# A change to a kernel

A Trainium2 kernel in raw Bass. Each change is traced through the code before it is run; then its result is given, and at the end why.

## The inputs

From the reference program:

~~~python
D_MODEL = 1024
BATCH = 1
SEQ = 2048
DEPTH = 1
N_MIXERS = 4
BLOCK = 128
EPS = 1e-6
SB_HEADS = 16
SB_HEAD_DIM = D_MODEL // SB_HEADS
SB_WIDTH = SB_HEADS * SB_HEAD_DIM
GM_WIDTH = 2 * D_MODEL
GM_CHUNK = 128
GM_GROUPS = 16
CV_WIDTH = 2 * D_MODEL
CV_KERNEL = 31
FX_HEADS = 16
FX_HEAD_DIM = D_MODEL // FX_HEADS
FX_WIDTH = FX_HEADS * FX_HEAD_DIM
kernel_name = "hybrid_sb_gmlp_conv_fox_trunk"
_drawn_inputs = setup_inputs
def setup_inputs(seed: int = 0) -> dict:
    key = jax.random.key(seed)
    ks = iter(jax.random.split(key, 32))
    nA, nB, nC, nD = _layer_counts()
    f32 = jnp.float32
    def nrm(shape, scale):
        return jax.random.normal(next(ks), shape, f32) * scale
    def gain(n, width):
        return 1.0 + nrm((n, width), 0.02)
    d_in = D_MODEL ** -0.5
    return {
        "x": nrm((BATCH, SEQ, D_MODEL), 1.0),
        "a_norm": gain(nA, D_MODEL),
        "a_w_in": nrm((nA, D_MODEL, 4 * SB_WIDTH), d_in),
        "a_w_out": nrm((nA, SB_WIDTH, D_MODEL), SB_WIDTH ** -0.5),
        "b_norm": gain(nB, D_MODEL),
        "b_w_in": nrm((nB, D_MODEL, 3 * GM_WIDTH), d_in),
        "b_v_ln_g": gain(nB, GM_WIDTH),
        "b_v_ln_b": nrm((nB, GM_WIDTH), 0.02),
        "b_w_s": nrm((nB, GM_GROUPS, GM_CHUNK, GM_CHUNK), GM_CHUNK ** -0.5),
        "b_b_s": 1.0 + nrm((nB, GM_GROUPS, GM_CHUNK), 0.1),
        "b_w_out": nrm((nB, GM_WIDTH, D_MODEL), GM_WIDTH ** -0.5),
        "c_norm": gain(nC, D_MODEL),
        "c_w_in": nrm((nC, D_MODEL, 3 * CV_WIDTH), d_in),
        "c_conv_w": nrm((nC, CV_KERNEL, CV_WIDTH), CV_KERNEL ** -0.5),
        "c_conv_b": nrm((nC, CV_WIDTH), 0.02),
        "c_ln_g": gain(nC, CV_WIDTH),
        "c_ln_b": nrm((nC, CV_WIDTH), 0.02),
        "c_w_out": nrm((nC, CV_WIDTH, D_MODEL), CV_WIDTH ** -0.5),
        "d_norm": gain(nD, D_MODEL),
        "d_w_in": nrm((nD, D_MODEL, 4 * FX_WIDTH + FX_HEADS), d_in),
        "d_b_f": 3.0 + nrm((nD, FX_HEADS), 0.5),
        "d_w_out": nrm((nD, FX_WIDTH, D_MODEL), FX_WIDTH ** -0.5),
        "final_norm": 1.0 + nrm((D_MODEL,), 0.02),
    }
def setup_inputs(seed=0):
    import zlib
    import numpy as np
    out = dict(_drawn_inputs(seed))
    spreads = {}
    factors = {'a_norm': 4.658, 'final_norm': 2.825}
    for name, (base, spread) in spreads.items():
        noise = np.random.default_rng([zlib.crc32(name.encode()), seed]).standard_normal(out[name].shape)
        drawn = base * np.exp(spread * noise) if base else spread * noise
        out[name] = __import__('jax').numpy.asarray(drawn.astype(out[name].dtype))
    for name, factor in factors.items():
        out[name] = (out[name] * factor).astype(out[name].dtype)
    return out
~~~

## The kernel

This version passes the check below. Parts that the changes do not touch are left out, as marked.

~~~python
import concourse.bass as bass
from concourse import mybir
from contextlib import ExitStack
F32 = mybir.dt.float32
F32R = mybir.dt.float32r
BF16 = mybir.dt.bfloat16
ALU = mybir.AluOpType
ACT = mybir.ActivationFunctionType
P = 128
S = 2048
D = 1024
H = 16
DH = D // H
KT = D // P
NB = S // P
CH = 512
NC = S // CH
CB = CH // P
EPS = 1e-6
Z_SCALE = DH ** -0.5
F32_BYTES = 4
TILE = KT * P * F32_BYTES
HEAD = S * F32_BYTES
TOP = 229344
AT_W_HI = TOP - TILE
AT_W_LO = TOP - 2 * TILE
AT_KL = AT_W_LO - 3 * HEAD // NC
AT_KH = AT_KL - HEAD
# ... lines 29 to 34 stand in the diff
    return ap.bitcast(F32)
def pass_waits(eng, passed):
    eng.sem_inc(passed, 1)
def rms_chain(nc, dve, chain, count, mean_sq, root, recip, tmp):
    def link(ins):
        nonlocal count
        ins.then_inc(chain, 1)
        count = count + 1
        dve.wait_ge(chain, count)
    link(nc.vector.reciprocal(recip, root))
    link(nc.vector.tensor_tensor(tmp, recip, recip, ALU.mult))
    link(nc.vector.tensor_tensor(tmp, tmp, mean_sq, ALU.mult))
    link(nc.vector.tensor_scalar(tmp, tmp, -0.5, 1.5, ALU.mult, ALU.add))
    link(nc.vector.tensor_tensor(recip, recip, tmp, ALU.mult))
    return count
CHAIN = 5
def phase_norm_and_v(nc, x, xT, a_norm, w_v, w_qkg, v_dram, hT_hi, hT_lo, ident, raw, xT_row, s_tile, s_vout, s_zout,
                     tile0_hi, tile0_lo):
    with ExitStack() as ctx:
        def sb(name, shape, dt):
            return ctx.enter_context(nc.sbuf_tensor(name, shape, dt))
        def pb(name):
            return ctx.enter_context(nc.psum_tensor(name, [P, CH], F32))
        def sem(name):
            return ctx.enter_context(nc.semaphore(name))
        w_hi = sb("wv_hi", [P, KT, CH], F32R)
        w_lo = sb("wv_lo", [P, KT, CH], F32R)
        xt = place(nc, "xt", [P, 2, D], F32, AT_W_LO)
        norm_col = sb("a_norm_col", [P, KT], F32)
        junk = sb("square_junk", [P, D], BF16)
        stg_hi = [sb(f"stage_hi{p}", [P, KT, P], F32R) for p in range(2)]
        stg_lo = [sb(f"stage_lo{p}", [P, KT, P], F32R) for p in range(2)]
        vst = sb("v_stage", [P, 2, CH], F32)
        stat = sb("stat", [P, 2, 4], F32)
        scale = sb("token_scale", [P, NB], F32)
        zeros = sb("zeros", [DH // 2, D // (DH // 2)], F32)
# ... lines 71 to 73 left out
        s_norm = sem("norm_col_loaded")
        s_x = [sem(f"x_loaded{p}") for p in range(2)]
# ... lines 76 to 80 left out
        s_sumsq = sem("sum_squares_ready")
        s_mean = sem("mean_square_ready")
        s_root = sem("root_ready")
# ... lines 84 to 97 left out
        quarter = [slice(2 * q, 2 * q + 2) for q in range(QW)]
        spot = [raw[:, 0, :], raw[:, 1, :], raw[:, 0, :], xt[:, 1, :], raw[:, 1, :], raw[:, 0, :], xt[:, 0, :], xt[:, 1, :]]
        w_raw = [place_n.rearrange("p (k n) -> p k n", k=2) for place_n in spot]
        with nc.Block() as block:
            @block.sync
            def _(sp):
# ... lines 104 to 106 left out
                def load_x(s, p, first=False):
                    if not first:
                        sp.wait_ge(s_sumsq, s - 1)
                    sp.dma_start(xt[:, p, :], x[bass.ds(s * P, P), :]).then_inc(s_x[p], 16)
# ... lines 111 to 115 left out
                sp.dma_start(norm_col[:], a_norm).then_inc(s_norm, 16)
# ... lines 117 to 135 left out
                for n in (6, 7):
                    sp.wait_ge(s_sumsq, NB - 7 + n)
# ... lines 138 to 144 left out
            def _(pool):
# ... lines 146 to 149 left out
                with pool.Fori(0, NB // 2) as i:
                    for p in range(2):
                        pool.wait_ge(s_lo, 2 * i + p + 1)
                        pass_waits(pool, s_passed)
                        nc.gpsimd.tensor_copy(hT_lo[:, :, bass.ts(2 * i + p, P)], as_f32(stg_lo[p][:])).then_inc(s_keep_lo, 1)
            @block.scalar
            def _(act):
                def squares(s, p, first=False):
                    act.wait_ge(s_x[p], 8 * (s - p) + 16)
                    if not first:
                        act.wait_ge(s_sumsq, s)
                    nc.scalar.activation(junk[:], xt[:, p, :], ACT.Square,
                                         accum_out=stat[:, p, 0:1]).then_inc(s_sumsq, 1)
                    act.wait_ge(s_mean, s + 1)
                    nc.scalar.activation(stat[:, p, 2:3], stat[:, p, 1:2], ACT.Sqrt).then_inc(s_root, 1)
# ... lines 165 to 171 left out
                def evacuate(s, p, block_of_s, half, first=False):
# ... lines 173 to 177 left out
                    nc.scalar.activation(vst[:, p, :], vp[p][:], ACT.Copy,
                                         scale=scale[:, bass.ds(block_of_s, 1)]).then_inc(s_vst, 1)
# ... lines 180 to 211 left out
                with act.Fori(0, NB // 2 - 1) as i:
# ... lines 213 to 220 left out
            def _(dve):
                def statistics(s, p):
                    dve.wait_ge(s_sumsq, s + 1)
                    nc.vector.tensor_scalar(stat[:, p, 1:2], stat[:, p, 0:1], 1.0 / D, EPS, ALU.mult, ALU.add).then_inc(s_mean, 1)
                    dve.wait_ge(s_root, s + 1)
                    rms_chain(nc, dve, s_chain, CHAIN * s, stat[:, p, 1:2], stat[:, p, 2:3], scale[:, bass.ds(s, 1)], stat[:, p, 3:4])
                def normed(s, p):
                    dve.wait_ge(s_xT[p], 8 * (s - p) + 16)
                    block = xT_row[:, p, :].rearrange("p (k t) -> p k t", k=KT)
                    nc.vector.tensor_tensor(block, block, norm_col[:].unsqueeze(2).to_broadcast([P, KT, P]),
                                            ALU.mult).then_inc(s_xn, 1)
                def stage_lo(s, p, first=False):
                    if not first:
# ... lines 234 to 237 left out
                def keep_hi(s, p):
                    nc.vector.tensor_copy(hT_hi[:, :, bass.ds(s * P, P)], as_f32(stg_hi[p][:])).then_inc(s_keep_hi, 1)
# ... lines 240 to 243 left out
                dve.wait_ge(s_norm, 16)
# ... lines 245 to 264 left out
                with dve.Fori(2, NB // 2 - 1) as i:
# ... lines 266 to 276 left out
                def reload(s, p, cols):
                    dve.wait_ge(s_v, s - 1)
                    nc.vector.tensor_copy(stg_hi[p][:], as_f32(hT_hi[:, :, cols]))
                    nc.vector.tensor_copy(stg_lo[p][:], as_f32(hT_lo[:, :, cols])).then_inc(s_stage, 1)
                dve.wait_ge(s_keep_hi, NB)
                dve.wait_ge(s_keep_lo, NB)
                reload(NB, 0, slice(0, P))
                for n in range(QW, 2 * QW):
# ... lines 285 to 294 stand in the diff
                nc.vector.tensor_tensor(tile0_lo[:], raw[:, 0, :].rearrange("p (k n) -> p k n", k=KT),
                                        as_f32(tile0_hi[:]), ALU.subtract)
            @block.tensor
            def _(pe):
                def products(p, ks):
                    for k in ks:
                        for n, (a, b) in enumerate(((stg_hi, w_hi), (stg_hi, w_lo), (stg_lo, w_hi))):
                            last = nc.tensor.matmul(vp[p][:], a[p][:, k, :], b[:, k, :],
                                                    start=(k == 0 and n == 0), stop=(k == KT - 1 and n == 2))
                    return last
                def project(s, p, staged, count, leaves=False, arrives=False):
                    pe.wait_ge(staged, count)
                    pe.wait_ge(s_vst, s - 1)
                    for q in range(QW):
                        if arrives:
                            pe.wait_ge(s_wlo, QW + q + 1)
                        last = products(p, range(2 * q, 2 * q + 2))
                        if leaves and q < QW - 1:
                            last.then_inc(s_wused, 1)
                    last.then_inc(s_v, 1)
                for q in range(QW):
                    pe.wait_ge(s_wlo, q + 1)
                    for p in range(2):
                        if q == 0:
                            pe.wait_ge(s_lo, p + 1)
                        last = products(p, range(2 * q, 2 * q + 2))
                        if q == QW - 1:
                            last.then_inc(s_v, 1)
                with pe.Fori(1, NB // 2 - 1) as i:
# ... lines 324 to 331 left out
                for b in range(NB):
                    turned = nc.tensor.transpose(sp_row[b // CB][:, (b % CB) * P:(b % CB + 1) * P],
                                                 scale[:, b:b + 1].to_broadcast([P, P]), ident[:])
                    if b % CB == CB - 1:
                        turned.then_inc(s_srow, 1)
                with pe.Fori(1, NB // 2) as i:
                    for p in range(2):
                        project(NB + 2 * i + p, p, s_stage, 2 * i + p + 1)
def phase_qkg(nc, w_qkg, v_dram, qk_hi, qk_lo, g_dram, dv_dram, hT_hi, hT_lo, raw, scale_row, s_wraw, s_vout,
              s_zout, tile0_hi, tile0_lo, head0, s_chunk, dv_head0, s_dv0, s_out):
    with ExitStack() as ctx:
        def sb(name, shape, dt):
            return ctx.enter_context(nc.sbuf_tensor(name, shape, dt))
        def sem(name):
            return ctx.enter_context(nc.semaphore(name))
        w_raw = raw[:].rearrange("p a (k n) -> p a k n", k=KT)
        w_hi = [tile0_hi, sb("w_hi1", [P, KT, P], F32R)]
        w_lo = [tile0_lo, sb("w_lo1", [P, KT, P], F32R)]
        out_hi = [sb(f"out_hi{h}", [P, NC // 2, CH], F32) for h in range(2)]
        out_lo = [sb(f"out_lo{h}", [P, NC // 2, CH], F32) for h in range(2)]
        va = place(nc, "v_here", [P, D], F32, AT_Q)
        vb = place(nc, "v_next", [P, D], F32, AT_Q + TILE)
        dv = place(nc, "dv_parts", [P, H, 2, DH], F32R, AT_KH)
        pp = [[ctx.enter_context(nc.psum_tensor(f"proj_ps{p}{c}", [P, CH], F32)) for c in range(NC)] for p in range(2)]
# ... lines 356 to 371 left out
        with nc.Block() as block:
            @block.sync
            def _(sp):
# ... lines 375 to 380 left out
                def load_dv(t):
                    sp.dma_start(va[:], v_dram[bass.ds(t * P, P), :]).then_inc(s_va, 16)
                    sp.dma_start(vb[:], v_dram[bass.ds(t * P + 1, P), :]).then_inc(s_va, 16)
# ... lines 384 to 388 left out
                def load(t, p, first=False):
                    if first:
                        sp.wait_ge(s_wlo1, 1)
                    else:
                        sp.wait_ge(s_wlo, t - 1)
                    sp.dma_start(w_raw[:, p, :, :], w_qkg[t + 2]).then_inc(s_wraw[p], 16)
# ... lines 395 to 397 left out
                def store(t):
                    rows = bass.ds(t * P, P)
                    for h in range(2):
                        cols = half_ready(t, h)
                        sp.dma_start(qk_hi[rows, cols], out_hi[h][:].rearrange("p c n -> p (c n)")).then_inc(s_out[h], 16)
                        sp.dma_start(qk_lo[rows, cols], out_lo[h][:].rearrange("p c n -> p (c n)")).then_inc(s_out[h], 16)
                def store_gate(t):
                    for h in range(2):
                        cols = half_ready(t, h)
                        sp.dma_start(g_dram[bass.ds((t - NQK) * P, P), cols],
                                     out_lo[h][:].rearrange("p c n -> p (c n)")).then_inc(s_out[h], 16)
# ... lines 409 to 428 left out
                for h in range(2):
                    sp.wait_ge(s_out[h], 32 * NQK)
# ... lines 431 to 433 left out
                sp.dma_start(as_f32(dv_head0[:]), dv_dram[0]).then_inc(s_dv0, 16)
# ... lines 435 to 455 left out
            def _(pe):
                def tile(t, p, first):
# ... lines 458 to 461 left out
                    for c in range(NC):
                        if not first:
                            pe.wait_ge(s_scaled, NC * (t - 2) + c + 1)
                        cols = slice(c * CH, (c + 1) * CH)
                        for k in range(KT):
                            for n, (a, b) in enumerate(((w_hi, hT_hi), (w_hi, hT_lo), (w_lo, hT_hi))):
                                last = nc.tensor.matmul(pp[p][c][:], a[p][:, k, :], b[:, k, cols],
                                                        start=(k == 0 and n == 0), stop=(k == KT - 1 and n == 2))
                        last.then_inc(s_pp, 1)
# ... lines 471 to 476 left out
            def _(act):
# ... lines 478 to 484 left out
                def dv_hi_of(t, first=False):
                    act.wait_ge(s_dif, t + 1)
                    if not first:
# ... lines 488 to 492 left out
                for p in range(2):
                    dv_hi_of(p, first=(p == 0))
                    tile_hi(p, ACT.Copy)
                with act.Fori(1, NQK // 2) as i:
# ... lines 497 to 499 left out
                with act.Fori(NQK // 2, NT // 2) as i:
# ... lines 501 to 503 left out
            def _(dve):
# ... lines 505 to 511 left out
                def tile_lo(t, p, op, stores):
# ... lines 513 to 516 left out
                    for c in range(NC):
                        h, n = c // (NC // 2), c % (NC // 2)
                        if stores is not None and n == 0:
                            dve.wait_ge(s_out[h], stores)
                        dve.wait_ge(s_pp, NC * t + c + 1)
                        nc.vector.tensor_tensor(out_lo[h][:, n, :], pp[p][c][:], scale_row[:, c * CH:(c + 1) * CH],
                                                ALU.mult).then_inc(s_scaled, 1)
# ... lines 524 to 530 left out
                with dve.Fori(1, NQK // 2) as i:
# ... lines 532 to 535 left out
                with dve.Fori(NQK // 2, NT // 2) as i:
                    for p in range(2):
                        tile_lo(2 * i + p, p, ALU.mult, 16 * (2 * i + p) + 16 * NQK)
def load_chunk(sp, head, qk_hi, qk_lo, j, loaded, with_hi=True, with_lo=True):
    q_t, kh_t, kl_t = head
    cols = slice(j * CH, (j + 1) * CH)
    for half in range(2):
        rows = slice(half * DH, (half + 1) * DH)
        if with_hi:
            sp.dma_start(as_f32(q_t[rows, cols]), (qk_hi, qk_lo)[half][0:DH, cols]).then_inc(loaded, 16)
            sp.dma_start(as_f32(kh_t[rows, cols]), qk_hi[D:D + DH, cols]).then_inc(loaded, 16)
        if with_lo:
            sp.dma_start(as_f32(kl_t[rows, cols]), qk_lo[D:D + DH, cols]).then_inc(loaded, 16)
def head_steps():
    return [(c, j, r) for c in range(NC) for j in range(c, NC) for r in range(CB)]
STEPS = head_steps()
HS = len(STEPS)
PAIR = 2 * HS
LEAD_SCORES = 8
LEAD_SCAN = 6
# ... lines 556 to 562 stand in the diff
        def pb(name):
            return ctx.enter_context(nc.psum_tensor(name, [P, CH], F32))
        def sem(name):
            return ctx.enter_context(nc.semaphore(name))
        q_t = [head0[0], sb("q_parts1", [P, S], F32R)]
        kh_t = [head0[1], sb("k_hi_twice1", [P, S], F32R)]
        kl_t = [head0[2], sb("k_lo_twice1", [P, S], F32R)]
        dv_t = [dv_head0, sb("dv_head1", [P, NB, P], F32R)]
        v_first = place(nc, "v_first_rows", [NB, D], F32, AT_SPARE)
        og_hi = place(nc, "first_o_hi", [P, KT, GT], F32, AT_KL)
        og_lo = place(nc, "first_o_lo", [P, KT, GT], F32, AT_DV)
        gate = place(nc, "first_gate", [P, KT, GT], F32, AT_SPARE)
        u_t = [[sb(f"u{n}_{r}", [P, CH], F32) for r in range(CB)] for n in range(RU)]
        rt_hi = [sb(f"r_turned_hi{n}", [P, CH], F32R) for n in range(RT)]
        rt_lo = [sb(f"r_turned_lo{n}", [P, CH], F32R) for n in range(RT)]
        o_st = [sb(f"o_stage{n}", [P, CH], F32) for n in range(RO)]
        wo_raw = sb("w_out_raw", [P, D], F32)
        unbroken = sb("unbroken", [P, CH], F32)
        z_ps = [pb(f"z_ps{n}") for n in range(RZ)]
        t_ps = [pb(f"turn_ps{n}") for n in range(RT)]
        o_ps = [pb(f"o_ps{n}") for n in range(RO)]
        s_qk = [sem(f"qk_loaded{p}") for p in range(2)]
        s_const = sem("constants_ready")
        s_z = sem("scores_ready")
        s_u = sem("u_ready")
        s_r = sem("scan_ready")
        s_t = sem("turned")
        s_hi = sem("r_hi_ready")
# ... lines 591 to 597 left out
        s_gated = sem("first_group_steps")
# ... lines 599 to 609 left out
        def turn_width(m):
            c, j, r = STEPS[m % HS]
            return (sigma_block(m) + 1) * P if j == c else CH
        with nc.Block() as block:
            @block.sync
            def _(sp):
                def load(h, p):
                    rows = bass.ds(h * DH, DH)
                    krows = bass.ds(h * DH + D, DH)
                    for half in range(2):
                        part = slice(half * DH, (half + 1) * DH)
                        sp.dma_start(as_f32(q_t[p][part, :]), (qk_hi, qk_lo)[half][rows, :]).then_inc(s_qk[p], 16)
                        sp.dma_start(as_f32(kh_t[p][part, :]), qk_hi[krows, :]).then_inc(s_qk[p], 16)
                        sp.dma_start(as_f32(kl_t[p][part, :]), qk_lo[krows, :]).then_inc(s_qk[p], 16)
                def load_v(h, p):
                    sp.dma_start(as_f32(dv_t[p][:]), dv_dram[h]).then_inc(s_dv[p], 16)
                load_chunk(sp, head0, qk_hi, qk_lo, NC - 1, s_chunk[NC - 1], with_hi=False)
                for h in range(2):
                    sp.wait_ge(s_gout[h], 32 * 2 * KT + 16 * KT)
# ... lines 629 to 634 stand in the diff
                    pass_waits(sp, s_passed)
                    rows = bass.ds((2 * pairs + p) * DH, DH)
                    sp.dma_start(o_hi[rows, c * CH:(c + 1) * CH], o_st[c % RO][0:DH, :]).then_inc(s_oout[c % RO], 16)
                    sp.dma_start(o_lo[rows, c * CH:(c + 1) * CH], o_st[c % RO][DH:P, :]).then_inc(s_oout[c % RO], 16)
                with sp.Fori(0, H // 2 - 1) as i:
                    for p in range(2):
                        for c in range(NC):
                            store(i, NC * p + c)
                        load(2 * i + 2 + p, p)
                        load_v(2 * i + 2 + p, p)
                def load_group(part, rows):
                    k = slice(rows.start // P, rows.stop // P)
                    for tile, src in ((gate, g_dram), (og_hi, o_hi), (og_lo, o_lo)):
                        sp.dma_start(tile[:, k, :], src[rows, 0:GT].rearrange("(k p) t -> p k t", p=P)).then_inc(s_group[part], 16)
                for g in range(2 * NC):
                    store(H // 2 - 1, g)
                    if g == NC - 1:
                        for n in range(2):
                            sp.wait_ge(s_oout[n], 32 * (H - 1) * NC // 2)
                        load_group(0, slice(0, (KT - 1) * P))
                    if g == NC:
                        sp.wait_ge(s_oout[0], 32 * ((H - 1) * NC // 2 + 1))
                        load_group(1, slice((KT - 1) * P, D))
            @block.gpsimd
            def _(pool):
                nc.gpsimd.memset(unbroken[:], 1.0).then_inc(s_const, 1)
                pool.wait_ge(s_const, 1)
                nc.gpsimd.affine_select(out=unbroken[:], in_=unbroken[:], compare_op=ALU.is_ge, fill=0.0, base=0,
                                        pattern=[[-1, CH]], channel_multiplier=1).then_inc(s_const, 1)
                for k in range(KT):
                    if k:
                        pool.wait_ge(s_wolo, k)
                    pool.dma_start(wo_raw[:], w_out[k * P:(k + 1) * P, :]).then_inc(s_woraw, 16)
                    pool.wait_ge(s_woraw, 16 * (k + 1))
                    nc.gpsimd.tensor_copy(wo_hi[:, k, :], wo_raw[:]).then_inc(s_wohi, 1)
                    pool.wait_ge(s_wohi, k + 1)
                    nc.gpsimd.tensor_tensor(wo_lo[:, k, :], wo_raw[:], as_f32(wo_hi[:, k, :]), ALU.subtract).then_inc(s_wolo, 1)
                done = 0
                def link(ins):
                    nonlocal done
                    done += 1
                    ins.then_inc(s_gated, 1)
                    pool.wait_ge(s_gated, done)
                pool.wait_ge(s_vT, 1)
                for part, k in enumerate((slice(0, KT - 1), slice(KT - 1, KT))):
                    pool.wait_ge(s_group[part], 48)
                    link(nc.gpsimd.tensor_tensor(og_hi[:, k, :], og_hi[:, k, :], og_lo[:, k, :], ALU.add))
                    blocks = og_hi[:, k, :].rearrange("p k (b t) -> p k b t", t=P)
                    start_v = vT[:, k, 0:GB].unsqueeze(3).to_broadcast([P, k.stop - k.start, GB, P])
                    link(nc.gpsimd.tensor_tensor(blocks, blocks, start_v, ALU.add))
                    link(nc.gpsimd.tensor_tensor(og_hi[:, k, :], og_hi[:, k, :], gate[:, k, :], ALU.mult))
                    link(nc.gpsimd.tensor_copy(first_hi[:, k, :], og_hi[:, k, :]))
                    link(nc.gpsimd.tensor_tensor(first_lo[:, k, :], og_hi[:, k, :], as_f32(first_hi[:, k, :]), ALU.subtract))
            def over_pairs(eng, body):
                body(0, True, False)
                with eng.Fori(1, H // 2 - 1) as i:
# ... lines 691 to 693 left out
            def _(pe):
                def scores(at, m):
                    p, (c, j, r) = (m // HS) % 2, STEPS[m % HS]
                    lo = score_cols(m)
                    tau = slice(c * CH + r * P, c * CH + (r + 1) * P)
                    sig = slice(j * CH + lo, (j + 1) * CH)
                    out = z_ps[m % RZ][:, 0:CH - lo]
                    nc.tensor.matmul(out, q_t[p][:, tau], kh_t[p][:, sig], start=True, stop=False)
                    nc.tensor.matmul(out, q_t[p][:, tau], kl_t[p][:, sig], start=False, stop=True).then_inc(s_z, 1)
                def scores_waits(at, m, first):
                    p = (m // HS) % 2
                    if first and m < NC * CB:
                        if m % CB == 0:
                            pe.wait_ge(s_chunk[m // CB], NLOAD)
# ... lines 708 to 710 left out
                def turn(m):
# ... lines 712 to 714 left out
                    for t in range(turn_width(m) // P):
                        lo = t * P if j == c else 0
                        last = nc.tensor.transpose(t_ps[m % RT][:, t * P:(t + 1) * P],
                                                   u_t[unit][t][:, r * P - lo:(r + 1) * P - lo], ident[:])
                    last.then_inc(s_t, 1)
                def scans_for(m):
                    return m - m % CB + CB
                def weigh(m):
# ... lines 723 to 728 left out
                    last = nc.tensor.matmul(out[:, 0:w], weights, rt_lo[m % RT][:, 0:w], start=False, stop=end)
                    if end:
                        last.then_inc(s_o, 1)
                for m in range(LEAD_SCORES):
                    if m % CB == 0:
                        pe.wait_ge(s_chunk[m // CB], NLOAD)
# ... lines 735 to 741 left out
                for k in range(KT):
                    last = nc.tensor.transpose(o_ps[1][:, k * NB:(k + 1) * NB], v_first[:, k * P:(k + 1) * P], ident[0:NB, 0:NB])
                last.then_inc(s_vturned, 1)
                def pair(at, first, last):
                    for n in range(PAIR):
                        if n % HS == 0:
                            pe.wait_ge(s_dv[n // HS], 16 * (at // PAIR + 1))
                        if n + LEAD_SCORES < PAIR or not last:
                            scores_waits(at, n + LEAD_SCORES, first)
                            scores(at, n + LEAD_SCORES)
                        if n + LEAD_TURN < PAIR or not last:
# ... lines 753 to 758 left out
            def _(act):
                def stick(at, m):
                    w = CH - score_cols(m)
# ... lines 762 to 771 left out
                def empty(at, g, first):
                    c, pairs = g % NC, at // PAIR
                    act.wait_ge(s_o, NC * 2 * pairs + g + 1)
                    if not (first and g < RO):
                        act.wait_ge(s_oout[c % RO], 32 * (NC * pairs + g // RO))
# ... lines 777 to 783 left out
                nc.scalar.activation(vT[:].rearrange("p k b -> p (k b)"), o_ps[1][:, 0:KT * NB], ACT.Copy).then_inc(s_vT, 1)
                def pair(at, first, last):
                    for m in range(LEAD_TURN, PAIR + LEAD_TURN):
                        if m + LEAD_SCAN < PAIR or not last:
                            stick(at, m + LEAD_SCAN)
                        done = chunk_end(m - LEAD_TURN)
                        if done is not None:
                            empty(at, done, first)
                        if m < PAIR or not last:
# ... lines 793 to 795 left out
            def _(dve):
                def scan(at, m):
                    c, j, r = STEPS[m % HS]
                    u = u_t[(m // CB) % RU][r][:, 0:CH - score_cols(m)]
                    start, other, op = 1.0, unbroken[:, 0:CH - score_cols(m)], ALU.max
                    if j != c:
                        other, op = u, ALU.min
                        w = CH - score_cols(m - CB)
# ... lines 804 to 806 left out
                    nc.vector.tensor_tensor_scan(u, u, other, start, ALU.mult, op).then_inc(s_r, 1)
# ... lines 808 to 812 left out
                dve.wait_ge(s_const, 2)
                for m in range(LEAD_SCAN):
                    scan(0, m)
                def pair(at, first, last):
                    for m in range(PAIR):
                        if m + LEAD_SCAN < PAIR or not last:
                            scan(at, m + LEAD_SCAN)
                        lo(at, m)
# ... lines 821 to 827 stand in the diff
        def sem(name):
            return ctx.enter_context(nc.semaphore(name))
# ... lines 830 to 845 stand in the diff
        s_gated = sem("gated")
# ... lines 847 to 852 stand in the diff
        s_root = sem("y_root")
# ... lines 854 to 872 stand in the diff
                    sp.wait_ge(s_oout[n], 32 * H * NC // 2)
                load(2, 0)
                for b in range(GB):
                    load_x(1, b, False)
                def ahead(t, p):
                    sp.wait_ge(s_mlo, t - 2)
                    load(t, p)
                    for b in range(GB):
                        load_x(t - 1, b, False)
                with sp.Fori(1, NG // 2 - 1) as i:
                    ahead(2 * i + 1, 1)
                    ahead(2 * i + 2, 0)
                ahead(NG - 1, 1)
                for b in range(GB):
# ... lines 887 to 895 stand in the diff
                        if not first:
                            pe.wait_ge(s_res, GB * (t - 2) + b + 1)
                        tok = slice(b * P, (b + 1) * P)
                        for f in range(2):
                            cols = slice(f * CH, (f + 1) * CH)
                            for k in range(KT):
# ... lines 902 to 924 stand in the diff
                    n = GB * t + b
                    dve.wait_ge(s_y, n + 1)
                    dve.wait_ge(s_x[b], 16 * (t + 1))
                    for f in range(2):
# ... lines 929 to 941 stand in the diff
                with dve.Fori(0, NG // 2 - 1) as i:
                    gate(2 * i + 2, 0)
                    for b in range(GB):
                        finish(2 * i + 1, 1, b)
# ... lines 946 to 953 stand in the diff
                    act.wait_ge(s_gated, t)
                    nc.scalar.activation(m_hi[p][:], oa[:, p], ACT.Copy).then_inc(s_mhi, 1)
                def finish(t, b, first=False):
                    n = GB * t + b
                    act.wait_ge(s_res, n + 1)
                    if not first:
                        act.wait_ge(s_sumsq, n)
                    nc.scalar.activation(junk[:], xt[:, b, :], ACT.Square, accum_out=stat[:, b, 0:1]).then_inc(s_sumsq, 1)
                    act.wait_ge(s_mean, n + 1)
                    nc.scalar.activation(stat[:, b, 2:3], stat[:, b, 1:2], ACT.Sqrt).then_inc(s_root, 1)
                    act.wait_ge(s_out, n + 1)
                    act.dma_start(out[bass.ds(t * GT + b * P, P), :], xt[:, b, :]).then_inc(s_stored[b], 16)
                hi(1, 1)
                for b in range(GB):
                    finish(0, b, first=(b == 0))
                with act.Fori(0, NG // 2 - 1) as i:
                    act.wait_ge(s_y, 2 * GB * i + GB)
                    hi(2 * i + 2, 0)
                    for b in range(GB):
                        finish(2 * i + 1, b)
# ... lines 974 to 981 stand in the diff
    v_dram = scratch("v_rows", [S + 1, D], F32)
    qk_hi = scratch("qk_hi_cols", [2 * D, S], F32)
    qk_lo = scratch("qk_lo_cols", [2 * D, S], F32)
    g_dram = scratch("gate_cols", [D, S], F32)
    dv_dram = scratch("dv_parts_dram", [H, P, NB, P], F32)
    o_hi = scratch("o_hi_cols", [D, S], F32)
    o_lo = scratch("o_lo_cols", [D, S], F32)
    with ExitStack() as ctx:
        def sem(name):
            return ctx.enter_context(nc.semaphore(name))
        ident = ctx.enter_context(nc.sbuf_tensor("ident", [P, P], F32))
        tile0_hi = place(nc, "w_hi0", [P, KT, P], F32R, AT_W_HI)
        tile0_lo = place(nc, "w_lo0", [P, KT, P], F32R, AT_W_LO)
        head0 = [place(nc, name, [P, S], F32R, offset)
                 for name, offset in (("q_parts0", AT_Q), ("k_hi_twice0", AT_KH), ("k_lo_twice0", AT_KL))]
# ... lines 997 to 1002 stand in the diff
        s_chunk = [sem(f"first_chunk_loaded{j}") for j in range(NC)]
        s_dv = [sem(f"dv_loaded{p}") for p in range(2)]
        s_gout = [sem(f"half_tile_stored{h}") for h in range(2)]
        s_oout = [sem(f"o_stored{n}") for n in range(RO)]
        with ExitStack() as projections:
            hT_hi = projections.enter_context(nc.sbuf_tensor("hT_hi", [P, KT, S], F32R))
            hT_lo = projections.enter_context(nc.sbuf_tensor("hT_lo", [P, KT, S], F32R))
            raw = projections.enter_context(nc.sbuf_tensor("w_raw", [P, 2, D], F32))
            xT_row = projections.enter_context(nc.sbuf_tensor("x_T_then_scale_row", [P, 2, D], F32))
            phase_norm_and_v(nc, x, xT, a_norm, w_v, w_qkg, v_dram, hT_hi, hT_lo, ident, raw, xT_row, s_tile, s_vout,
                             s_zout, tile0_hi, tile0_lo)
            phase_qkg(nc, w_qkg, v_dram, qk_hi, qk_lo, g_dram, dv_dram, hT_hi, hT_lo, raw,
                      xT_row[:].rearrange("p a n -> p (a n)"), s_tile, s_vout, s_zout, tile0_hi, tile0_lo, head0, s_chunk,
                      dv_head0, s_dv[0], s_gout)
        vT = ctx.enter_context(nc.sbuf_tensor("v_first_T", [P, KT, NB], F32))
# ... lines 1018 to 1025 stand in the diff
    from concourse.bass_utils import run_bass_kernel_spmd
    w_in = np.asarray(inputs["a_w_in"])[0]
    w_v = w_in[:, 2 * D:3 * D].reshape(KT, P, D // CH, CH).transpose(2, 1, 0, 3)
    w_qkg = np.concatenate([w_in[:, :2 * D], w_in[:, 3 * D:]], axis=1).reshape(KT, P, 3 * KT, P).transpose(2, 1, 0, 3)
    x = np.ascontiguousarray(np.asarray(inputs["x"])[0, ::-1])
    arrays = {
        "in_x": x,
        "in_xT": np.ascontiguousarray(x.reshape(NB, P, KT, P).transpose(0, 3, 2, 1)),
        "in_a_norm": np.ascontiguousarray(np.asarray(inputs["a_norm"])[0].reshape(KT, P).T),
# ... lines 1035 to 1037 left out
        "in_final_norm": np.ascontiguousarray(np.asarray(inputs["final_norm"])),
# ... lines 1039 to 1041 left out
    out = nc.dram_tensor("out", (S, D), F32, kind="ExternalOutput").ap()
# ... lines 1043 to 1045 left out
~~~

## The check

Each version is built for the chip and then run in the instruction-level simulator with its race detector on. The run must end, and the outputs must be finite and agree with the reference within bounds. A version can fail by a data race, a semaphore race, a deadlock, NaN or inf, wrong values, a read of memory that it has not written, or a refusal by the build. The simulator fills memory that was never written with NaN and refuses most reads of bytes that still belong to an earlier tile.

## Change 1, to the kernel above

~~~diff
--- before.py
+++ after.py
@@ -29,6 +29,8 @@
 AT_Q = AT_KH - HEAD
 AT_DV = AT_Q - HEAD
 AT_SPARE = AT_DV - HEAD
+AT_GATE1 = TOP - HEAD
+AT_NORM = AT_GATE1 - TILE
 def place(nc, name, shape, dt, offset):
     return nc.alloc_sbuf_tensor_at(name, shape, dt, offset=offset)
 def as_f32(ap):
@@ -285,10 +287,12 @@
                     lo_w(n)
                 reload(NB + 1, 1, slice(P, 2 * P))
                 nc.vector.memset(zeros[:], 0.0).then_inc(s_zero, 1)
+                reload(NB + 2, 0, slice(2 * P, 3 * P))
                 for c in range(NC):
                     dve.wait_ge(s_srow, c + 1)
                     nc.vector.tensor_copy(xT_row[:].rearrange("p a n -> p (a n)")[:, c * CH:(c + 1) * CH], sp_row[c][:])
-                with dve.Fori(1, NB // 2) as i:
+                reload(NB + 3, 1, slice(3 * P, 4 * P))
+                with dve.Fori(2, NB // 2) as i:
                     for p in range(2):
                         reload(NB + 2 * i + p, p, bass.ts(2 * i + p, P))
                 dve.wait_ge(s_tile0, 1)
@@ -556,7 +560,7 @@
 LEAD_TURN = 3
 RU, RZ, RT, RO = 4, 2, 4, 2
 def phase_attention(nc, qk_hi, qk_lo, v_dram, dv_dram, g_dram, w_out, o_hi, o_lo, wo_hi, wo_lo, ident, vT, head0,
-                    s_chunk, dv_head0, s_dv, s_gout, s_oout, first_hi, first_lo):
+                    s_chunk, dv_head0, s_dv, s_gout, s_oout, first_hi, first_lo, final_norm, norm_row, gate1, s_early):
     with ExitStack() as ctx:
         def sb(name, shape, dt):
             return ctx.enter_context(nc.sbuf_tensor(name, shape, dt))
@@ -629,6 +633,8 @@
                 sp.dma_start(v_first[:], v_dram[0:S, :].rearrange("(b p) n -> b p n", p=P)[:, 0, :]).then_inc(s_vfirst, 16)
                 load(1, 1)
                 load_v(1, 1)
+                sp.dma_start(norm_row[:], final_norm.rearrange("(a n) -> a n", a=1).to_broadcast([P, D])).then_inc(s_early, 16)
+                sp.dma_start(gate1[:], g_dram.rearrange("(k p) t -> p k t", p=P)[:, :, GT:2 * GT]).then_inc(s_early, 16)
                 def store(pairs, g):
                     c, p = g % NC, g // NC
                     sp.wait_ge(s_ost, NC * 2 * pairs + g + 1)
@@ -821,7 +827,7 @@
                 over_pairs(dve, pair)
 GB = 2
 GT = GB * P
-def phase_output(nc, x, final_norm, o_hi, o_lo, g_dram, out, wo_hi, wo_lo, vT, s_oout, first_hi, first_lo):
+def phase_output(nc, x, o_hi, o_lo, g_dram, out, wo_hi, wo_lo, vT, s_oout, first_hi, first_lo, norm_row, gate1, s_early):
     with ExitStack() as ctx:
         def sb(name, shape, dt):
             return ctx.enter_context(nc.sbuf_tensor(name, shape, dt))
@@ -830,16 +836,15 @@
         NG = S // GT
         oa = sb("o_part_hi", [P, 2, KT, GT], F32)
         ob = sb("o_part_lo", [P, 2, KT, GT], F32)
-        gt = sb("gate", [P, 2, KT, GT], F32)
+        gt = [sb("gate0", [P, KT, GT], F32), gate1]
         m_hi = [first_hi, sb("gated_hi1", [P, KT, GT], F32R)]
         m_lo = [first_lo, sb("gated_lo1", [P, KT, GT], F32R)]
         xt = sb("x_again", [P, GB, D], F32)
-        norm_row = sb("final_norm_row", [P, D], F32)
         junk = sb("square_junk2", [P, D], BF16)
         stat = sb("stat2", [P, GB, 5], F32)
+        last_sum = sb("last_block_sum", [P, 1], F32)
         yp = [[[ctx.enter_context(nc.psum_tensor(f"y_ps{p}{b}{f}", [P, CH], F32)) for f in range(2)]
                for b in range(GB)] for p in range(2)]
-        s_norm = sem("final_norm_loaded")
         s_in = [sem(f"group_loaded{p}") for p in range(2)]
         s_x = [sem(f"x_again_loaded{b}") for b in range(GB)]
         s_sum = sem("o_sums")
@@ -847,6 +852,8 @@
         s_mhi = sem("gated_hi_ready")
         s_mlo = sem("gated_lo_ready")
         s_y = sem("y_ready")
+        s_half = sem("last_block_half_ready")
+        s_halfres = sem("last_block_half_residual")
         s_res = sem("residual_added")
         s_sumsq = sem("y_sum_squares")
         s_mean = sem("y_mean_square")
@@ -854,19 +861,19 @@
         s_chain = sem("y_rms_chain")
         s_out = sem("out_ready")
         s_stored = [sem(f"out_stored{b}") for b in range(GB)]
+        s_last = sem("last_columns_stored")
         with nc.Block() as block:
             @block.sync
             def _(sp):
-                sp.dma_start(norm_row[:], final_norm.rearrange("(a n) -> a n", a=1).to_broadcast([P, D])).then_inc(s_norm, 16)
-                def load(t, p):
-                    for tile, src in ((oa, o_hi), (ob, o_lo), (gt, g_dram)):
-                        sp.dma_start(tile[:, p, :, :],
-                                     src.rearrange("(k p) t -> p k t", p=P)[:, :, bass.ds(t * GT, GT)]).then_inc(s_in[p], 16)
+                def load(t, p, with_gate=True):
+                    sources = [(oa[:, p], o_hi), (ob[:, p], o_lo)] + [(gt[p][:], g_dram)] * with_gate
+                    for tile, src in sources:
+                        sp.dma_start(tile, src.rearrange("(k p) t -> p k t", p=P)[:, :, bass.ds(t * GT, GT)]).then_inc(s_in[p], 16)
                 def load_x(t, b, first):
                     if not first:
                         sp.wait_ge(s_stored[b], 16 * t)
                     sp.dma_start(xt[:, b, :], x[bass.ds(t * GT + b * P, P), :]).then_inc(s_x[b], 16)
-                load(1, 1)
+                load(1, 1, with_gate=False)
                 for b in range(GB):
                     load_x(0, b, True)
                 for n in range(2):
@@ -887,9 +894,10 @@
                     load_x(NG - 1, b, False)
                 for b in range(GB):
                     sp.wait_ge(s_stored[b], 16 * NG)
+                sp.wait_ge(s_last, 16)
             @block.tensor
             def _(pe):
-                def group(t, p, first):
+                def group(t, p, first, last_group=False):
                     if not (first and p == 0):
                         pe.wait_ge(s_mlo, t)
                     for b in range(GB):
@@ -902,23 +910,30 @@
                                 for n, (a, w) in enumerate(((m_hi, wo_hi), (m_hi, wo_lo), (m_lo, wo_hi))):
                                     last = nc.tensor.matmul(yp[p][b][f][:], a[p][:, k, tok], w[:, k, cols],
                                                             start=(k == 0 and n == 0), stop=(k == KT - 1 and n == 2))
+                            if last_group and b == GB - 1 and f == 0:
+                                last.then_inc(s_half, 1)
                         last.then_inc(s_y, 1)
                 for p in range(2):
                     group(p, p, True)
-                with pe.Fori(1, NG // 2) as i:
+                with pe.Fori(1, NG // 2 - 1) as i:
                     for p in range(2):
                         group(2 * i + p, p, False)
+                group(NG - 2, 0, False)
+                group(NG - 1, 1, False, last_group=True)
             @block.vector
             def _(dve):
                 def gate(t, p):
-                    dve.wait_ge(s_in[p], 24 * (t + p))
+                    if p == 1:
+                        dve.wait_ge(s_in[p], 24 * (t + 1) - 16)
+                    else:
+                        dve.wait_ge(s_in[p], 24 * t)
                     nc.vector.tensor_tensor(oa[:, p], oa[:, p], ob[:, p], ALU.add).then_inc(s_sum, 1)
                     dve.wait_ge(s_sum, 2 * t - 1)
                     blocks = oa[:, p].rearrange("p k (b t) -> p k b t", t=P)
                     start_v = vT[:, :, bass.ds(t * GB, GB)].unsqueeze(3).to_broadcast([P, KT, GB, P])
                     nc.vector.tensor_tensor(blocks, blocks, start_v, ALU.add).then_inc(s_sum, 1)
                     dve.wait_ge(s_sum, 2 * t)
-                    nc.vector.tensor_tensor(oa[:, p], oa[:, p], gt[:, p], ALU.mult).then_inc(s_gated, 1)
+                    nc.vector.tensor_tensor(oa[:, p], oa[:, p], gt[p][:], ALU.mult).then_inc(s_gated, 1)
                     dve.wait_ge(s_mhi, t)
                     nc.vector.tensor_tensor(m_lo[p][:], oa[:, p], as_f32(m_hi[p][:]), ALU.subtract).then_inc(s_mlo, 1)
                 def finish(t, p, b):
@@ -929,13 +944,27 @@
                         cols = slice(f * CH, (f + 1) * CH)
                         last = nc.vector.tensor_tensor(xt[:, b, cols], yp[p][b][f][:], xt[:, b, cols], ALU.add)
                     last.then_inc(s_res, 1)
+                    norm_block(n, b)
+                def finish_last(p, b):
+                    n = GB * NG - 1
+                    dve.wait_ge(s_x[b], 16 * NG)
+                    dve.wait_ge(s_half, 1)
+                    nc.vector.tensor_tensor(xt[:, b, 0:CH], yp[p][b][0][:], xt[:, b, 0:CH], ALU.add).then_inc(s_halfres, 1)
+                    dve.wait_ge(s_y, n + 1)
+                    nc.vector.tensor_tensor(xt[:, b, CH:D], yp[p][b][1][:], xt[:, b, CH:D], ALU.add).then_inc(s_res, 1)
+                    dve.wait_ge(s_sumsq, n + 2)
+                    nc.vector.tensor_tensor(stat[:, b, 0:1], stat[:, b, 0:1], last_sum[:], ALU.add).then_inc(s_halfres, 1)
+                    dve.wait_ge(s_halfres, 2)
+                    norm_block(n, b, halves=True)
+                def norm_block(n, b, halves=False):
                     dve.wait_ge(s_sumsq, n + 1)
                     nc.vector.tensor_scalar(stat[:, b, 1:2], stat[:, b, 0:1], 1.0 / D, EPS, ALU.mult, ALU.add).then_inc(s_mean, 1)
                     dve.wait_ge(s_root, n + 1)
                     rms_chain(nc, dve, s_chain, CHAIN * n, stat[:, b, 1:2], stat[:, b, 2:3], stat[:, b, 3:4], stat[:, b, 4:5])
-                    nc.vector.scalar_tensor_tensor(xt[:, b, :], xt[:, b, :], stat[:, b, 3:4], norm_row[:],
-                                                   ALU.mult, ALU.mult).then_inc(s_out, 1)
-                dve.wait_ge(s_norm, 16)
+                    for cols in (slice(0, CH), slice(CH, D)) if halves else (slice(0, D),):
+                        nc.vector.scalar_tensor_tensor(xt[:, b, cols], xt[:, b, cols], stat[:, b, 3:4], norm_row[:, cols],
+                                                       ALU.mult, ALU.mult).then_inc(s_out, 1)
+                dve.wait_ge(s_early, 32)
                 gate(1, 1)
                 for b in range(GB):
                     finish(0, 0, b)
@@ -946,8 +975,8 @@
                     gate(2 * i + 3, 1)
                     for b in range(GB):
                         finish(2 * i + 2, 0, b)
-                for b in range(GB):
-                    finish(NG - 1, 1, b)
+                finish(NG - 1, 1, 0)
+                finish_last(1, 1)
             @block.scalar
             def _(act):
                 def hi(t, p):
@@ -974,8 +1003,19 @@
                     hi(2 * i + 3, 1)
                     for b in range(GB):
                         finish(2 * i + 2, b)
-                for b in range(GB):
-                    finish(NG - 1, b)
+                finish(NG - 1, 0)
+                n, b = GB * NG - 1, GB - 1
+                act.wait_ge(s_halfres, 1)
+                act.wait_ge(s_sumsq, n)
+                nc.scalar.activation(junk[:, 0:CH], xt[:, b, 0:CH], ACT.Square, accum_out=last_sum[:]).then_inc(s_sumsq, 1)
+                act.wait_ge(s_res, n + 1)
+                nc.scalar.activation(junk[:, CH:D], xt[:, b, CH:D], ACT.Square, accum_out=stat[:, b, 0:1]).then_inc(s_sumsq, 1)
+                act.wait_ge(s_mean, n + 1)
+                nc.scalar.activation(stat[:, b, 2:3], stat[:, b, 1:2], ACT.Sqrt).then_inc(s_root, 1)
+                for f in range(2):
+                    cols = slice(f * CH, (f + 1) * CH)
+                    act.wait_ge(s_out, n + 1 + f)
+                    act.dma_start(out[n * P:(n + 1) * P, cols], xt[:, b, cols]).then_inc(s_stored[b] if f == 0 else s_last, 16)
 def stick_breaking_layer(nc, x, xT, a_norm, w_v, w_qkg, w_out, final_norm, out):
     def scratch(name, shape, dt):
         return nc.dram_tensor(name, shape, dt, kind="Internal").ap()
@@ -997,6 +1037,9 @@
         dv_head0 = place(nc, "dv_head0", [P, NB, P], F32R, AT_DV)
         first_hi = place(nc, "gated_hi0", [P, KT, GT], F32R, AT_Q)
         first_lo = place(nc, "gated_lo0", [P, KT, GT], F32R, AT_KH)
+        norm_row = place(nc, "final_norm_row", [P, D], F32, AT_NORM)
+        gate1 = place(nc, "gate1", [P, KT, GT], F32, AT_GATE1)
+        s_early = sem("final_norm_and_gate1_loaded")
         s_tile = [sem(f"w_tile_loaded{p}") for p in range(2)]
         s_vout = [sem(f"v_stored{p}") for p in range(2)]
         s_zout = sem("zero_row_stored")
@@ -1018,8 +1061,8 @@
         wo_hi = ctx.enter_context(nc.sbuf_tensor("wo_hi", [P, KT, D], F32R))
         wo_lo = ctx.enter_context(nc.sbuf_tensor("wo_lo", [P, KT, D], F32R))
         phase_attention(nc, qk_hi, qk_lo, v_dram, dv_dram, g_dram, w_out, o_hi, o_lo, wo_hi, wo_lo, ident, vT, head0,
-                        s_chunk, dv_head0, s_dv, s_gout, s_oout, first_hi, first_lo)
-        phase_output(nc, x, final_norm, o_hi, o_lo, g_dram, out, wo_hi, wo_lo, vT, s_oout, first_hi, first_lo)
+                        s_chunk, dv_head0, s_dv, s_gout, s_oout, first_hi, first_lo, final_norm, norm_row, gate1, s_early)
+        phase_output(nc, x, o_hi, o_lo, g_dram, out, wo_hi, wo_lo, vT, s_oout, first_hi, first_lo, norm_row, gate1, s_early)
 def kernel(**inputs):
     import numpy as np
     import concourse.bacc as bacc
~~~

### Trace

1. Hunks, in order.
 - Constants: `AT_GATE1 = TOP - HEAD` and `AT_NORM = AT_GATE1 - TILE`.
 - `phase_norm_and_v`, DVE: reloads of blocks 2 and 3 move around the `s_srow` copies, and the Fori starts at 2.
 - `phase_attention`: new parameters, and two SP DMAs into `norm_row` and `gate1` that increment `s_early`.
 - `phase_output`: `gt` is a list with `gate1` as slot 1, `last_sum` is added, `s_norm` is dropped, `s_half`, `s_halfres`, `s_last` are added, and group 1 loads without its gate.
 - PE: the last two groups are peeled, with an increment of `s_half`.
 - DVE: `gate` has new wait counts, and `finish_last` and `norm_block` are new.
 - ACT: the last block is peeled into two half squares and two half stores.
 - Top level: `norm_row`, `gate1` placed, `s_early` created, calls updated.

2. Reload order. The question is whether moving `reload(NB + 2, ...)` ahead of the `s_srow` wait can block. It waits `s_v >= 17`, which needs `project(16)`. The PE Fori after the transposes starts at i=1, so it projects 18 onward; 16 and 17 belong before the transposes, in the left-out lines 324 to 331. `project(16)` and `project(17)` use stages 1 and 2, which are already produced. `reload(NB + 3, ...)` waits 18, also met before any later stage. `s_stage` goes 3, 4 for blocks 18, 19, matching `2 * i + p + 1` at i=1. The Fori from 2 gives blocks 20 to 31 with columns `bass.ts(4, P)` to `bass.ts(15, P)`, so all 16 blocks are reloaded once. On the printed lines this closes.

3. Addresses of the placed tensors. TILE = 8*128*4 = 4096 and HEAD = 2048*4 = 8192.
 - `AT_W_HI` = 225248, `AT_W_LO` = 221152.
 - `AT_KL` = 221152 - 6144 = 215008, since `3 * HEAD // NC` = 24576 // 4.
 - `AT_KH` = 206816, `AT_Q` = 198624, `AT_DV` = 190432, `AT_SPARE` = 182240.
 - `AT_GATE1` = 229344 - 8192 = 221152, `AT_NORM` = 217056.
 `gate1` is [P, 8, 256] F32, 8192 bytes: 221152 to 229344. `norm_row` is [P, 1024] F32, 4096 bytes: 217056 to 221152.

4. Is anything alive there during attention? The tiles `w_hi0` and `w_lo0` fill 221152 to 229344 and are finished after the projections. However, `head0[2]`, `k_lo_twice0`, is [P, 2048] F32R at `AT_KL`: 215008 to 223200. `norm_row` starts 2048 bytes into it and covers its columns 512 to 1535. `gate1` covers 221152 to 223200, its columns 1536 to 2047. So three quarters of `kl_t[0]` lies under the two new tensors.

5. Is `kl_t[0]` in use at the time? `kl_t = [head0[2], ...]`, and `scores` reads `kl_t[p][:, sig]` with p = (m // HS) % 2, so every even head uses it. For head 0, `STEPS` begins c=0, j=0, r=0..3, then j=1: `sig` ends at 1024, and steps 4 to 7 read columns 512 to 1023, bytes 217056 to 219104. Steps 8 to 11 read columns 1024 to 1535, and steps 12 to 15 read 1536 to 2047. Head 0 has HS = (4+3+2+1)*4 = 40 steps, so columns above 511 are read through all of it, and again by heads 2 to 14.

6. Does a wait order the two DMAs with those reads? SP issues `load_chunk(..., NC - 1, ..., with_hi=False)`, waits for `s_gout`, issues the `v_first` load, `load(1, 1)`, `load_v(1, 1)`, and then directly `sp.dma_start(norm_row[:], ...)` and `sp.dma_start(gate1[:], ...)`. The waits on `s_ost`, which follow PE's work, come only inside `store`, after both DMAs. PE's side waits for `s_chunk` and never for `s_early`; the only printed wait on `s_early` is `dve.wait_ge(s_early, 32)` in `phase_output`. Part of lines 629 to 632 is not printed, but a wait there could not cover head 0's 40 steps without also preceding `load(1, 1)`, and the later heads remain in any case.

7. Later writers of the same bytes. In `sp.Fori(0, H // 2 - 1)`, `load(2 * i + 2 + p, p)` at i=0, p=0 writes `kl_t[0]` for head 2, over `norm_row` and the front of `gate1`. At the end `load_group` loads `og_hi` at `AT_KL`, 215008 to 223200, over them again. Thus even a lucky schedule would leave the final gain and k=0,1 of group 1's gate holding other data.

8. `gate` counts. For group 1 only two loads arrive on slot 1: 24*(1+1) - 16 = 32, correct. Group 3: 24*4 - 16 = 80 = 32 + 48, correct. Group 2 on slot 0: 48, one triple, correct. Dropping the gate from `load(1, 1)` is consistent.

9. `finish_last`. n = 15. `s_half` reaches 1 after bank f=0 stops, and f=1 goes to another bank, so DVE's read of `yp[1][1][0]` meets no PE write. ACT's two squares raise `s_sumsq` from 15 to 17, and DVE waits 17 before adding `last_sum`. `s_halfres` reaches 2, and DVE waits for it. `norm_block` then waits 16, already passed. `s_out` goes 16, 17, and ACT waits 16 then 17. The two stores add 16 to `s_stored[1]`, totalling 128 = 16*NG, and 16 to `s_last`; SP waits for both. Every operand is an ordinary SBUF or PSUM operand of its engine. These counts agree.

10. Peeled PE groups: the Fori covers groups 2 to 5, then 6 and 7 follow with slots 0 and 1. Group 7 is NG - 1. No gap appears.

11. Weighing. The overlap of step 4 is fixed by the constants, and steps 5 to 7 show PE reads and DMA writes on the same SBUF bytes with nothing between them. This arises near the start of attention, well before wrong output could be compared. The bytes are written under both names, so no never-written read comes earlier on the printed lines. The forecast is a data race between the early loads of `norm_row` and `gate1` and the use of `k_lo_twice0`, with wrong values behind it.

Verdict before the run: it fails with a data race (chance of passing: 3 in 100).

### Result

The version failed with a data race.

~~~text
RaceCondition: Single-core race (core 0)
WRITE(final_norm_row_57) without proper synchronization with prior op READ(k_lo_twice0_53) which is PE instruction #3104, but this WRITE is only synchronized with PE instructions through #3088. The current op is SDMA packets on HWDGE queue of SP (qSPDynamicHW) engines 0,1,2,3,4,5,6,7,8,9,10,11,12,13,14,15 (#227 on engine 0).
Prior Instruction I-2435 :  PE Matmult out=[dt.float32@z_ps1_set:[[512, 128], [1, 512]]] in=[dt.float32r@k_lo_twice0_53_set+512:[[2048, 128], [1, 512]], dt.float32r@q_parts0_51_set+384:[[2048, 128], [1, 128]]] start_tensor_calc=False stop_tensor_calc=True tile_size=(128, 128) tile_position=(0, 0)  update:S[scores_ready]++1
Current Instruction I-2145 :  SP DMACopy out=[dt.float32@final_norm_row_57_set:[[1024, 128], [1, 1024]]] in=[dt.float32@in_final_norm_set:[[0, 128], [1, 1024]]] queue=qSPDynamicHW mode=Copy oob_is_err=True cce_op=AluOpType.bypass single_packet=False ant_dge_precooked=True  update:S[final_norm_and_gate1_loaded]+=16
~~~

## Trying a fix

Steps 4 to 7 found it: `final_norm_row` at 217056 to 221152 lies in `k_lo_twice0`, which PE still reads at #3104 while SP is ordered only through #3088; `gate1` shares the fault. Both need bytes free from their early loads until `phase_output`, clear of `load_group` too.

~~~diff
--- before.py
+++ after.py
@@ -30,6 +30,7 @@
 AT_DV = AT_Q - HEAD
 AT_SPARE = AT_DV - HEAD
-AT_GATE1 = TOP - HEAD
-AT_NORM = AT_GATE1 - TILE
+AT_NORM = AT_W_HI
+AT_FIRST = AT_NORM - 5 * HEAD
+AT_GATE1 = AT_FIRST - HEAD
 def place(nc, name, shape, dt, offset):
     return nc.alloc_sbuf_tensor_at(name, shape, dt, offset=offset)
@@ -573,8 +574,8 @@
         kl_t = [head0[2], sb("k_lo_twice1", [P, S], F32R)]
         dv_t = [dv_head0, sb("dv_head1", [P, NB, P], F32R)]
-        v_first = place(nc, "v_first_rows", [NB, D], F32, AT_SPARE)
-        og_hi = place(nc, "first_o_hi", [P, KT, GT], F32, AT_KL)
-        og_lo = place(nc, "first_o_lo", [P, KT, GT], F32, AT_DV)
-        gate = place(nc, "first_gate", [P, KT, GT], F32, AT_SPARE)
+        v_first = place(nc, "v_first_rows", [NB, D], F32, AT_FIRST)
+        og_hi = place(nc, "first_o_hi", [P, KT, GT], F32, AT_FIRST + 4 * HEAD)
+        og_lo = place(nc, "first_o_lo", [P, KT, GT], F32, AT_FIRST + HEAD)
+        gate = place(nc, "first_gate", [P, KT, GT], F32, AT_FIRST)
         u_t = [[sb(f"u{n}_{r}", [P, CH], F32) for r in range(CB)] for n in range(RU)]
         rt_hi = [sb(f"r_turned_hi{n}", [P, CH], F32R) for n in range(RT)]
@@ -1036,6 +1037,6 @@
                  for name, offset in (("q_parts0", AT_Q), ("k_hi_twice0", AT_KH), ("k_lo_twice0", AT_KL))]
         dv_head0 = place(nc, "dv_head0", [P, NB, P], F32R, AT_DV)
-        first_hi = place(nc, "gated_hi0", [P, KT, GT], F32R, AT_Q)
-        first_lo = place(nc, "gated_lo0", [P, KT, GT], F32R, AT_KH)
+        first_hi = place(nc, "gated_hi0", [P, KT, GT], F32R, AT_FIRST + 2 * HEAD)
+        first_lo = place(nc, "gated_lo0", [P, KT, GT], F32R, AT_FIRST + 3 * HEAD)
         norm_row = place(nc, "final_norm_row", [P, D], F32, AT_NORM)
         gate1 = place(nc, "gate1", [P, KT, GT], F32, AT_GATE1)
~~~

`norm_row` takes 225248 to 229344 and `gate1` 176096 to 184288, outside head 0's tensors, 190432 to 223200. `v_first` ends at 188384. The five first-group tensors fill 184288 to 225248, written after head 14 is finished. Attention's printed stack sums to 158720 bytes, 175104 if 16 KiB is reserved below it, so `gate1` should clear it. The risks are left-out allocations and a fault in the output tail that the race hid; its counts agree. Chance of passing: 85 in 100.

The patched version passed the check.

The run confirms that the race is gone, and that the new addresses fit beside the left-out allocations under the check; the patched version was not run on a chip. It cures the fault: both early loads stay, with no added wait, and end on bytes that neither the later head loads nor `load_group` touch. The price is a new layout for `v_first` and the five first-group tensors. No run tested one of those moves alone.

## Why change 1 failed

The deciding rule comes from code and message: a DMA's write needs synchronization with a compute engine's earlier reads of its bytes, whichever tensor name they were read under. A fixed offset gives no such order.

Before the change, `norm_row` was an `sb` tensor of `phase_output`, loaded there under `s_norm`, and group 1's gate was loaded in the same phase under `s_in[1]`. Neither lay over a tensor that attention was reading.

A chip would be harmed too (not run): the Trainium skill's page on the architecture's big picture calls unsynced concurrent access to the same memory a real hazard, and `load_group` later writes `og_hi` over all of `norm_row` before the last use of the gain.

The trace in hindsight. The forecast was right, by the right cause; steps 3 to 6 decided it. The message shows `k_lo_twice0` read from column 512, where step 5 placed the reads of steps 4 to 7.

A remark in step 6 is false, that part of lines 629 to 632 is not printed: lines 629 to 634 stand whole in the diff and hold no wait before the two DMAs. Its conclusion stands, and the message confirms it. Step 5 says too much where it has columns above 511 read through all 40 steps of head 0: its steps 0 to 3, with c=0 and j=0, read only columns below 512, and the reads above begin at step 4. The overlap and the race are the same.

Step 2 rested on left-out PE lines for projects 16 and 17. The patched version keeps that reload order and passed, so the doubt is settled for the check. The counts of steps 8 and 9 recount correctly, 32, 80, 48 and 17, 128, and stand unchanged in the patched version. The second fault of step 7, later loads over `norm_row` and `gate1`, is absent there by address: `norm_row` begins at 225248, where `og_hi` now ends, and `gate1` ends at 184288, below head 0's tensors and the first group's.

To carry over. When a change places a tensor at a fixed offset and loads it earlier, compare its byte range with that of every other tensor, placed or allocated on the stack, that may be in use between that load and its last read, here the even-head `k_lo_twice0` and then `first_o_hi`. An overlap is safe only where the other tensor's accesses to the shared bytes are ordered before the load of those bytes or after their last read.
